# A change to a kernel

A Trainium2 kernel in raw Bass. Each change is traced through the code before it is run; then its result is given, and at the end why.

## The inputs

From the reference program:

~~~python
D_MODEL = 1024
BATCH = 1
SEQ = 256
DEPTH = 2
CHUNK = 64
HG_HEADS = 4
HG_DK = 128
HG_W = HG_HEADS * HG_DK
RET_HEADS = 4
RET_DK = 128
RET_DV = 256
RET_QK = RET_HEADS * RET_DK
RET_V = RET_HEADS * RET_DV
ML_HEADS = 4
ML_DK = 128
ML_DV = 256
ML_QK = ML_HEADS * ML_DK
ML_V = ML_HEADS * ML_DV
CONV_W = 4
D_FF = 4 * D_MODEL
EPS = 1e-6
GATE_CAP = 15.0
ROPE_BASE = 10000.0
N_EVEN = (DEPTH + 1) // 2
N_ODD = DEPTH // 2
EVEN_IN = 4 * HG_W + 2 * RET_QK + 2 * RET_V
EVEN_OUT = HG_W + RET_V
ODD_IN = 2 * ML_QK + 2 * ML_V + 2 * ML_HEADS
DEPTH_2 = 1
N_HEADS_ATTN = 8
HEAD_DIM = 64
ATTN_WIDTH = N_HEADS_ATTN * HEAD_DIM
MOBA_BLOCK = 256
MOBA_TOPK = 3
Q_CHUNK = 32
ROPE_THETA = 500000.0
ROT_DIM = HEAD_DIM // 4
CONV_WIDTH = 512
CONV_K = 3
N_BRANCH = 2
IN_COLS = 3 * ATTN_WIDTH + 3 * CONV_WIDTH + N_BRANCH * D_MODEL
N_GROUPS = 4
EXPERTS_PER_GROUP = 8
N_EXPERTS = N_GROUPS * EXPERTS_PER_GROUP
TOPK_IN_GROUP = 2
D_EXPERT = 512
MOE_BLOCK = 128
N_MOD = 6
def setup_inputs(seed=0):
    out = dict(first_inputs(seed))
    for name, value in second_inputs(seed + 1).items():
        if name != "x":
            out[name + "_2"] = value
    return out
def setup_inputs(seed=0):
    import zlib
    import numpy as np
    out = dict(_drawn_inputs(seed))
    spreads = {}
    factors = {'hg_lower_bound': 2.865,
     'od_conv_b': 6.742,
     'b_ada_2': 5.265,
     'g_norm1_2': 8.0,
     'g_norm2_2': 35.877,
     'g_q_2': 64.0,
     'g_k_2': 64.0,
     'conv_b_2': 64.0,
     'b_rg_2': 64.0,
     'b_re_2': 64.0,
     'w_pa_2': 3.709}
    for name, (base, spread) in spreads.items():
        noise = np.random.default_rng([zlib.crc32(name.encode()), seed]).standard_normal(out[name].shape)
        drawn = base * np.exp(spread * noise) if base else spread * noise
        out[name] = __import__('jax').numpy.asarray(drawn.astype(out[name].dtype))
    for name, factor in factors.items():
        out[name] = (out[name] * factor).astype(out[name].dtype)
    return out
~~~

## The kernel

This version passes the check below. Parts that the changes do not touch are left out, as marked.

~~~python
from contextlib import ExitStack
import numpy as np
import concourse.bass as bass
from concourse import mybir
F32 = mybir.dt.float32
ALU = mybir.AluOpType
ACT = mybir.ActivationFunctionType
AX = mybir.AxisListType
P = 128
T = 256
TT = T // P
D = 1024
KT = D // P
FF = 4096
EPS = 1e-6
NB = 512
CH = 64
HG_H, HG_D = 4, 128
RV_H, RV_D = 4, 256
QK = 128
AH, AD = 8, 64
NE, NG, EG, DE = 32, 4, 8, 512
GCAP = 15.0
# ... lines 24 to 46 stand in the diff
C_NEG = C_CAU + P
# ... lines 48 to 50 left out
C_ONE = C_FIRST + 8
C_PLACE = C_ONE + P
C_KEEP = C_PLACE + 64
M_LEV = 0
M_DEC = M_LEV + 8 * P
M_CS = M_DEC + 4 * 3 * P
M_END = M_CS + 4 * 64
R_G = 0
R_CW = 32
R_CB = 64
R_G1, R_G2 = 72, 80
R_CW2 = 88
R_CB2 = 100
R_C = 104
# ... lines 65 to 67 left out
Y_BLOCKS = [B_EV_OUT + EV_OUT - 1, B_MLP0 + MLP_B - 1, B_OD_OUT + OD_OUT - 1, B_MLP1 + MLP_B - 1]
NGRP = FF // NB
# ... lines 70 to 77 stand in the diff
def shape_constants():
    i = np.arange(P)
    s, t = i[:, None], i[None, :]
    keep = np.zeros((P, C_KEEP), np.float32)
# ... lines 82 to 90 left out
    half = 8
    inv = (500000.0 ** (-np.arange(0, 2 * half, 2, dtype=np.float32) / np.float32(2 * half))).astype(np.float32)
    ang = (pos[:, None] * inv[None, :]).astype(np.float32)
    for tt in range(TT):
# ... lines 95 to 107 left out
        at = M_DEC + h * 3 * P
# ... lines 109 to 114 left out
    for tt in range(TT):
# ... lines 116 to 118 left out
def block_program(nc, A, out, dump=None):
    ctx = ExitStack()
    with ctx:
        sems = {}
        def sem(name):
            if name not in sems:
                sems[name] = ctx.enter_context(nc.semaphore(name))
            return sems[name]
# ... lines 127 to 130 left out
        X = sb("x_rows", P, TT, D)
        XN = sb("xn_rows", P, TT, D)
        HT = sb("h_cols", P, KT, T)
        PR = sb("proj_rows", P, TT, 10 * NB)
        W = sb("weights", P, SLOTS, BW)
        AR = sb("arena", P, 14592)
        GA = sb("ga_rows", P, 2, D)
        CK = sb("constants", P, C_KEEP)
        GC = sb("g_cols", P, R_END)
        BC = sb("b_ada_cols", P, 48)
        MC = sb("mod_cols", P, 4, KT)
        GM = sb("gain_cols", P, 2, KT)
        ST = sb("stats", P, 256)
# ... lines 144 to 148 left out
        PS = ctx.enter_context(nc.psum_tensor("PS", [P, 8, NB], F32))
        GB = PR[:, 0, 0:D]
        def ar(at, *shape):
            n = int(np.prod(shape))
            v = AR[:, at:at + n]
            if len(shape) == 1:
                return v
            names = "abcd"[:len(shape)]
            return v.rearrange(f"p ({' '.join(names)}) -> p {' '.join(names)}",
                               **{c: k for c, k in zip(names[:-1], shape[:-1])})
        K1 = 1024
# ... lines 160 to 173 left out
        HB = ar(4 * K1, 2 * K1)
# ... lines 175 to 185 left out
        BGT = ar(9 * K1 + 16, 4, T)
        YBT = ar(10 * K1 + 16, 4, T)
        YAT = ar(11 * K1 + 16, 4, T)
        YA = ar(12 * K1 + 16, 2, 512)
        MT = ar(0, 8, T)
# ... lines 191 to 196 stand in the diff
        H2R = ar(0, TT, D)
        XG = ar(2 * K1, KT, P)
# ... lines 199 to 208 left out
        CS = ST[:, 104:112]
        IDN = CK[:, C_ID:C_ID + P]
        ONE = CK[:, C_ONE:C_ONE + P]
        def colb(ap, n):
            return ap.unsqueeze(2).to_broadcast([P, ap.shape[1], n])
# ... lines 214 to 218 left out
        def rounds(eng):
            eng.wait_ge(sem("rounds"), 1)
            return eng.value_load(RNDS[0:1, 0:1], min_val=1, max_val=T // CAP)
        def slot_of(b):
            return b % SLOTS
        def fulls(b):
            return 16 * (b // SLOTS + 1)
        def n_type(w, at):
            return w[:, bass.ds(at, NB)].rearrange("(k p) n -> p k n", p=P)
        def k_type(w, at):
            return w[bass.ds(at, NB), :].rearrange("(k p) n -> p k n", p=P)
        def wn(s):
            return W[:, s, :].rearrange("p (k n) -> p k n", k=KT)
# ... lines 232 to 235 left out
        def _(sp):
            def load(b, src):
                s = slot_of(b)
                if b >= SLOTS:
# ... lines 240 to 249 stand in the diff
                w1, w2 = A["mlp_w1"][l], A["mlp_w2"][l]
                load(base, n_type(w1, 0))
                load(base + 1, n_type(w1, NB))
                load(base + 2, k_type(w2, 0))
                with sp.Fori(0, (NGRP - 2) // 2) as i:
                    for c in range(4):
                        b = base + 3 + c
                        s = slot_of(b)
                        sp.wait_ge(sem("block_used"), i * 4 + (b - SLOTS + 1))
                        g = 1 + c // 2
# ... lines 260 to 271 stand in the diff
            for b in range(IN2):
                load(B_IN2 + b, n_type(A["w_in_2"][0], b * NB))
            load(B_PA, k_type(A["w_pa_2"][0], 0))
            load(B_PB, k_type(A["w_pb_2"][0], 0))
            for b in range(WO):
                load(B_WO + b, k_type(A["w_o_2"][0], b * NB))
            w1f = A["w1_2"][0].rearrange("e d f -> (e d) f")
# ... lines 279 to 290 stand in the diff
                        else:
# ... lines 292 to 297 stand in the diff
                  .then_inc(sem("out_stored"), 16)
            sp.wait_ge(sem("out_stored"), 32)
            if dump is not None:
                sp.dma_start(dump, X[:, :, :]).then_inc(sem("out_stored"), 16)
                sp.wait_ge(sem("out_stored"), 48)
# ... lines 303 to 320 stand in the diff
                if n >= 2:
# ... lines 322 to 344 stand in the diff
            def quad(bank, srcs):
# ... lines 346 to 348 left out
            def transpose_stream(n):
                for q in range(4):
                    tt, half = q // 2, q % 2
                    if half == 0:
                        pe.wait_ge(sem("xn_ready"), 2 * n + tt + 1)
# ... lines 354 to 397 stand in the diff
            nc.tensor.transpose(PS[:, 1, 0:48], AR[0:48, P:2 * P], IDN[0:48, 0:48])\
# ... lines 399 to 407 stand in the diff
            last.then_inc(sem("hg_qT_raw"), 1)
            proj_block(B_EV_IN + 2)
# ... lines 410 to 449 left out
            for tt in range(TT):
                for h in range(4):
# ... lines 452 to 454 left out
                    if tt:
# ... lines 456 to 462 stand in the diff
# ... lines 463 to 486 left out
            def mixed_T(srcs, evac_name, ready, base, first_bank_wait=None):
                for q, (tt, col, wv) in enumerate(srcs):
# ... lines 489 to 491 left out
                    quad(4 + q % 4, [PR[:, tt, col + j * P:col + (j + 1) * P] for j in range(4)])\
# ... lines 493 to 501 stand in the diff
            pe.wait_ge(sem("mix_T"), 6)
            for i in range(EV_OUT):
                last = out_block(B_EV_OUT + i, YT, 4 * i, i == 0, i == EV_OUT - 1)
            def mlp(l, base, norm):
                transpose_stream(norm)
                pe.wait_ge(sem("hT_ready"), 4 * norm + 4)
                def up(s, full, h):
                    pe.wait_ge(sem(f"slot{s}_full"), full)
# ... lines 510 to 516 left out
                    last.then_inc(sem("block_used"), 1)
# ... lines 518 to 529 stand in the diff
                up(slot_of(base + 1), fulls(base + 1), 1)
                down(slot_of(base + 2), fulls(base + 2), 0, H0 + 2, True, False)
                with pe.Fori(0, (NGRP - 2) // 2) as i:
                    for g in (1, 2):
                        b = base + 1 + 2 * g
                        up(slot_of(b), i * 16 + fulls(b), (g + 1) % 2)
# ... lines 536 to 546 stand in the diff
                    last = mm(PS[0:4, 7, g * T:(g + 1) * T], WG[:, k, 4 * g:4 * g + 4], HT[:, k, :],
# ... lines 548 to 552 left out
            pe.wait_ge(sem("proj_taken"), EV_IN + 2)
# ... lines 554 to 566 left out
            for h in range(4):
# ... lines 568 to 585 stand in the diff
            mixed_T([(0, 2048, 1), (1, 2048, 1), (0, 2560, 1), (1, 2560, 1)], "mix_T", "od_y", 6)
            pe.wait_ge(sem("mix_T"), 10)
            for i in range(OD_OUT):
# ... lines 589 to 598 stand in the diff
# ... lines 599 to 637 left out
            for tt in range(TT):
                quad(4 + tt, [YA[:, tt, j * P:(j + 1) * P] for j in range(4)]).then_inc(sem("ya_T_raw"), 1)
            pe.wait_ge(sem("ya_T"), 2)
            pe.wait_ge(sem("proj_taken"), E0 + IN2)
            out_block(B_PA, YAT, 0, True, True)
            pe.wait_ge(sem("yb_ready"), 1)
            out_block(B_PB, YBT, 0, True, True, bank=4)
            pe.wait_ge(sem("merged"), 1)
            for q in range(4):
                tt, half = q // 2, q % 2
# ... lines 648 to 653 left out
            pe.wait_ge(sem("hT_ready"), 24)
# ... lines 655 to 702 left out
                    last.then_inc(sem("block_used"), 2)
# ... lines 704 to 732 left out
                last.then_inc(sem("block_used"), 2)
            with pe.Fori(0, n_rounds) as r:
                pe.wait_ge(sem("ex_places"), r * PAIRS + 1)
# ... lines 736 to 740 left out
                pe.wait_ge(sem("ex_y0"), r * PAIRS + PAIRS)
                pe.wait_ge(sem("ex_y1"), r * PAIRS + PAIRS)
                pe.wait_ge(sem("ex_swT"), r * PAIRS + PAIRS)
# ... lines 744 to 750 stand in the diff
            chain = [0]
            def link(ins):
                chain[0] += 1
                ins.then_inc(sem("act_step"), 1)
                act.wait_ge(sem("act_step"), chain[0])
            n_proj = [0]
            def evac(cols, func, scale=1.0):
                n = n_proj[0]
                act.wait_ge(sem("block_used"), PROJ_BLOCKS[n] + 1)
                src = PS[:, 2 * (n % 2):2 * (n % 2) + 2, :]
                a(PR[:, :, cols:cols + NB], src, func, scale=scale).then_inc(sem("proj_taken"), 1)
                n_proj[0] += 1
# ... lines 763 to 770 stand in the diff
            ):
                for i in range(2):
                    ld("rows_in", AR[at + 8 * i:at + 8 * i + 8, 0:P], src[i])
            ld("rows_in", AR[R_CW:R_CW + 32, 0:P], A["od_conv_w"][0].rearrange("j (k p) -> (j k) p", p=P))
            ld("rows_in", AR[R_CB:R_CB + 8, 0:P], A["od_conv_b"].rearrange("a (k p) -> (a k) p", p=P))
            ld("rows_in", AR[R_G1:R_G1 + 8, 0:P], A["g_norm1_2"].rearrange("a (k p) -> (a k) p", p=P))
            ld("rows_in", AR[R_G2:R_G2 + 8, 0:P], A["g_norm2_2"].rearrange("a (k p) -> (a k) p", p=P))
            ld("rows_in", AR[R_CW2:R_CW2 + 12, 0:P], A["conv_w_2"][0].rearrange("j (k p) -> (j k) p", p=P))
            ld("rows_in", AR[R_CB2:R_CB2 + 4, 0:P], A["conv_b_2"].rearrange("a (k p) -> (a k) p", p=P))
            ld("rows_in", AR[R_C:R_C + 8, 0:P], A["c_2"].rearrange("a (k p) -> (a k) p", p=P))
            ld("rows_in", AR[0:48, P:2 * P], A["b_ada_2"].rearrange("a (k p) -> (a k) p", p=P))
            ld("lb_in", LB, A["hg_lower_bound"].partition_broadcast(P))
            ld("mix_in", MX, A["mix"])
            ld("head_in", HN[:, 0:128], A["ev_hg_norm_g"][0].partition_broadcast(P))
            ld("head_in", HN[:, 128:384], A["ev_ret_norm_g"][0].partition_broadcast(P))
# ... lines 786 to 793 left out
            ld("router_in", WR[:, :, NG:NG + NE], A["w_re_2"][0].rearrange("(k p) n -> p k n", p=P))
# ... lines 795 to 800 stand in the diff
            a(CS, GC[:, R_C:R_C + 8], ACT.Silu).then_inc(sem("c_silu"), 1)
# ... lines 802 to 845 left out
            def relus(l, base, i, g):
                h = g % 2
                for j in range(2):
                    if j == 0:
                        act.wait_ge(sem("hid_raw"), i * 2 + (NGRP * l + g + 1))
                    else:
                        act.wait_ge(sem("block_used"), i * 4 + (base + max(1, 2 * g)))
# ... lines 853 to 860 left out
# ... lines 861 to 871 stand in the diff
# ... lines 872 to 923 left out
            for h in range(AH):
                a(AS[:, h, 0:P], AS[:, h, 0:P], ACT.Exp, bias=ST[:, 32 + h:33 + h], scale=AD ** -0.5,
                  accum_out=ST[:, 48 + h:49 + h]).then_inc(sem("at_exp"), 1)
                a(AS[:, h, P:3 * P], AS[:, h, P:3 * P], ACT.Exp, bias=ST[:, 40 + h:41 + h], scale=AD ** -0.5,
                  accum_out=ST[:, 56 + h:57 + h]).then_inc(sem("at_exp"), 1)
# ... lines 929 to 938 left out
            for q in range(4):
                tt, half = q // 2, q % 2
# ... lines 941 to 946 stand in the diff
# ... lines 947 to 951 left out
            n_rounds = rounds(act)
# ... lines 953 to 956 left out
                act.wait_ge(sem("block_used"), n * 6 + (B_MOE + 2))
# ... lines 958 to 970 left out
        def _(dve):
            v = nc.vector
            chain = [0]
            def link(ins):
                chain[0] += 1
                ins.then_inc(sem("dve_step"), 1)
                dve.wait_ge(sem("dve_step"), chain[0])
            def tell(ins, name, value):
# ... lines 979 to 998 stand in the diff
                    tt, half = q // 2, q % 2
                    dve.wait_ge(sem("xT_ready"), 4 * n + q + 1)
# ... lines 1001 to 1027 stand in the diff
                for tt in range(TT):
# ... lines 1029 to 1035 stand in the diff
            link(v.tensor_tensor(BO, BO, LB[:, 2, :], ALU.max))
# ... lines 1037 to 1043 left out
            dve.wait_ge(sem("proj_taken"), 2)
# ... lines 1045 to 1104 left out
            dve.wait_ge(sem("proj_taken"), 6)
# ... lines 1106 to 1124 left out
            dve.wait_ge(sem("proj_taken"), 4)
# ... lines 1126 to 1128 left out
            dve.sem_inc(sem("hg_y"), 1)
            for h in range(4):
# ... lines 1131 to 1150 stand in the diff
            head_norm(PS[:, 0:4, :].rearrange("p b (h d) -> p (b h) d", h=2),
# ... lines 1152 to 1155 left out
            def hidden(l, i, g):
                h = g % 2
                for j in range(2):
# ... lines 1159 to 1172 stand in the diff
            tell(v.memset(CRv[:, :, 0:3], 0.0), "pad", 1)
# ... lines 1174 to 1198 left out
            dve.sem_inc(sem("wexp_in"), 1)
            dve.wait_ge(sem("wexp"), 1)
# ... lines 1201 to 1214 stand in the diff
            link(v.reciprocal(ST[:, 128:136], ST[:, 128:136]))
# ... lines 1216 to 1218 left out
            dve.sem_inc(sem("ml_taken"), 1)
            dve.wait_ge(sem("ml_sq"), 1)
            gate = [PR[:, tt, 2048:3072].rearrange("p (h d) -> p h d", h=4) for tt in range(TT)]
            dve.wait_ge(sem("proj_taken"), EV_IN + OD_IN)
# ... lines 1223 to 1225 left out
            residual(2)
# ... lines 1227 to 1239 stand in the diff
                for i in range(2):
# ... lines 1241 to 1254 left out
            dve.wait_ge(sem("proj_taken"), E0 + 6)
# ... lines 1256 to 1282 left out
            dve.wait_ge(sem("block_used"), B_PA + 1)
            ga, gb = PR[:, :, 3072:4096], PR[:, :, 4096:5120]
            dve.wait_ge(sem("proj_taken"), E0 + 10)
# ... lines 1286 to 1288 left out
            dve.wait_ge(sem("block_used"), B_PB + 1)
            for tt in range(TT):
                y = PS[:, 4 + 2 * tt:6 + 2 * tt, :].rearrange("p a b -> p (a b)")
# ... lines 1292 to 1306 stand in the diff
            link(v.tensor_tensor(L, PS[:, 4, 0:128].rearrange("p (t n) -> p t n", t=2)[:, :, 0:NG + NE],
                                 midb(RB[:, :], TT), ALU.add))
            dve.sem_inc(sem("router_taken"), 1)
# ... lines 1310 to 1361 left out
            dve.sem_inc(sem("rounds"), 1)
# ... lines 1363 to 1375 left out
            def pair(n, i, last_pair):
                dve.wait_ge(sem("ex_silu"), n + 1)
                dve.wait_ge(sem("block_used"), n * 6 + (B_MOE + 4))
# ... lines 1379 to 1387 left out
                dve.wait_ge(sem("block_used"), n * 6 + (B_MOE + 6))
                v.tensor_copy(YSB[:, NB:D], PS[:, 7, :]).then_inc(sem("ex_y1"), 1)
            with dve.Fori(0, n_rounds) as r:
# ... lines 1391 to 1393 left out
                with dve.Fori(0, PAIRS - 1) as i:
                    pair(r * PAIRS + i, i, False)
# ... lines 1396 to 1402 stand in the diff
       "w_pb_2", "w_o_2", "w_rg_2", "b_rg_2", "w_re_2", "b_re_2", "w1_2", "w3_2", "w2_2"]
def kernel(**inputs):
# ... lines 1405 to 1407 left out
    keep, mix = shape_constants()
    arrays, A = {}, {}
# ... lines 1410 to 1418 left out
~~~

## The check

Each version is built for the chip and then run in the instruction-level simulator with its race detector on. The run must end, and the outputs must be finite and agree with the reference within bounds. A version can fail by a data race, a semaphore race, a deadlock, NaN or inf, wrong values, a read of memory that it has not written, or a refusal by the build. The simulator fills memory that was never written with NaN and refuses most reads of bytes that still belong to an earlier tile.

## Change 1, to the kernel above

~~~diff
--- before.py
+++ after.py
@@ -24,23 +24,22 @@
 SLOTS = 4
 BW = 4096
 BIG = 1.0e30
-EV_IN, ADA_A, EV_OUT = 10, 6, 3
+EV_IN, EV_OUT = 10, 3
 MLP_B = 2 * (FF // NB)
-OD_IN, ADA_B, OD_OUT = 6, 6, 2
+OD_IN, OD_OUT = 6, 2
 IN2, PA, PB, WO = 10, 1, 1, 2
 B_EV_IN = 0
-B_ADA_A = B_EV_IN + EV_IN
-B_EV_OUT = B_ADA_A + ADA_A
+B_EV_OUT = B_EV_IN + EV_IN
 B_MLP0 = B_EV_OUT + EV_OUT
 B_OD_IN = B_MLP0 + MLP_B
-B_ADA_B = B_OD_IN + OD_IN
-B_OD_OUT = B_ADA_B + ADA_B
+B_OD_OUT = B_OD_IN + OD_IN
 B_MLP1 = B_OD_OUT + OD_OUT
 B_IN2 = B_MLP1 + MLP_B
 B_PA = B_IN2 + IN2
 B_PB = B_PA + PA
 B_WO = B_PB + PB
 B_MOE = B_WO + WO
+ADA = 6
 C_ID = 0
 C_TRI = C_ID + P
 C_CAU = C_TRI + P
@@ -70,8 +69,6 @@
 CAP = 64
 PAIRS = NE // 2
 SLOT_MOE = (4, 5, 3, 0, 1, 2)
-def ada_block(j):
-    return B_ADA_A + j if j < ADA_A else B_ADA_B + j - ADA_A
 def moe_fulls(c):
     s = SLOT_MOE[c]
     return len([b for b in range(B_MOE) if b % SLOTS == s]) if s < SLOTS else 0
@@ -191,6 +188,8 @@
         H1 = [ar(i * K1, 4, T) for i in range(2)]
         HR = [ar(2 * K1 + 512 * i, 2, T) for i in range(4)]
         PRF = PR[:, :, :].rearrange("p a b -> p (a b)")
+        AW = [PRF[:, 2 * K1 + x * BW:2 * K1 + (x + 1) * BW].rearrange("p (k n) -> p k n", k=KT) for x in range(2)]
+        AC = ar(4 * K1, ADA, NB)
         CWC = ar(8 * K1, TT, NE)
         SEL = ar(8 * K1 + 64, TT, NE)
         RK = ar(8 * K1 + 128, TT, NE)
@@ -240,10 +239,12 @@
                     sp.wait_ge(sem("block_used"), b - SLOTS + 1)
                 sp.dma_start(W[:, s, :].rearrange("p (k n) -> p k n", n=src.shape[2]), src)\
                   .then_inc(sem(f"slot{s}_full"), 16)
+            xv = A["x"][0].rearrange("(t p) n -> p t n", p=P)
+            for tt in range(TT):
+                sp.dma_start(X[:, tt, :], xv[:, tt, :]).then_inc(sem(f"x{tt}_in"), 16)
+            sp.dma_start(CK[:, :], A["keep"]).then_inc(sem("const_in"), 16)
             for b in range(EV_IN):
                 load(B_EV_IN + b, n_type(A["ev_w_in"][0], b * NB))
-            for b in range(ADA_A):
-                load(B_ADA_A + b, n_type(A["w_ada_2"][0], b * NB))
             for b in range(EV_OUT):
                 load(B_EV_OUT + b, k_type(A["ev_w_out"][0], b * NB))
             def mlp_loads(l, base):
@@ -260,12 +261,14 @@
                         src = n_type(w1, i * (2 * NB) + (g + 1) * NB) if c % 2 == 0 else k_type(w2, i * (2 * NB) + g * NB)
                         sp.dma_start(W[:, s, :].rearrange("p (k n) -> p k n", n=src.shape[2]), src)\
                           .then_inc(sem(f"slot{s}_full"), 16)
+                    for x in range(2):
+                        sp.wait_ge(sem("ada_free"), i * 2 + (ADA * l + x + 1))
+                        sp.dma_start(AW[x], n_type(A["w_ada_2"][0], i * (2 * NB) + (ADA * l + x) * NB))\
+                          .then_inc(sem(f"ada{x}_full"), 16)
                 load(base + MLP_B - 1, k_type(w2, (NGRP - 1) * NB))
             mlp_loads(0, B_MLP0)
             for b in range(OD_IN):
                 load(B_OD_IN + b, n_type(A["od_w_in"][0], b * NB))
-            for b in range(ADA_B):
-                load(B_ADA_B + b, n_type(A["w_ada_2"][0], (ADA_A + b) * NB))
             for b in range(OD_OUT):
                 load(B_OD_OUT + b, k_type(A["od_w_out"][0], b * NB))
             mlp_loads(1, B_MLP1)
@@ -279,12 +282,11 @@
             w3f = A["w3_2"][0].rearrange("e d f -> (e d) f")
             w2f = A["w2_2"][0].rearrange("e d f -> (e d) f")
             sp.wait_ge(sem("mg_T"), 4)
-            n_rounds = rounds(sp)
-            with sp.Fori(0, n_rounds) as r:
+            def round_loads(before):
                 with sp.Fori(0, PAIRS) as i:
                     for c in range(6):
                         kind, x = c // 2, c % 2
-                        sp.wait_ge(sem("block_used"), r * (6 * PAIRS) + i * 6 + (B_MOE + c - 5))
+                        sp.wait_ge(sem("block_used"), before + i * 6 + (B_MOE + c - 5))
                         if kind < 2:
                             w = (w1f, w3f)[kind]
                             src = w[bass.ds(i * (2 * D) + x * D, D), :].rearrange("(k p) n -> p k n", p=P)
@@ -292,6 +294,11 @@
                             src = w2f[bass.ds(i * (2 * DE) + x * DE, DE), :].rearrange("(k p) n -> p k n", p=P)
                         sp.dma_start(moe_slot(c).rearrange("p (k n) -> p k n", n=src.shape[2]), src)\
                           .then_inc(sem(f"slot{SLOT_MOE[c]}_full"), 16)
+            round_loads(0)
+            n_rounds = rounds(sp)
+            with sp.If(n_rounds > 1):
+                with sp.Fori(1, n_rounds) as r:
+                    round_loads(r * (6 * PAIRS))
             for tt in range(TT):
                 sp.wait_ge(sem("x_final"), tt + 1)
                 sp.dma_start(out[0].rearrange("(t p) n -> p t n", p=P)[:, tt, :], X[:, tt, :])\
@@ -303,18 +310,27 @@
         @block.gpsimd
         def _(pool):
             powers = [0]
-            def power(a, b):
+            def power(a, b, n, name, count):
                 powers[0] += 1
+                pool.wait_ge(sem(name), count)
+                nc.gpsimd.tensor_scalar(ST[:, a:b], ST[:, a:b], 1.0 / n, EPS, ALU.mult, ALU.add)\
+                    .then_inc(sem("mean_ready"), 1)
                 pool.wait_ge(sem("mean_ready"), powers[0])
                 nc.gpsimd.tensor_tensor(ST[:, a:b], ST[:, a:b], ST[:, 192:192 + b - a], ALU.pow)\
                     .then_inc(sem("rstd_ready"), 1)
+            def norm_powers(n):
+                for tt in range(TT):
+                    power(tt, tt + 1, D, "x_sq", 2 * n + tt + 1)
+            def y_powers(r):
+                for tt in range(TT):
+                    power(2 + tt, 3 + tt, D, "y_sq", 2 * r + tt + 1)
             def gains(r, name, count):
                 pool.wait_ge(sem(name), count)
                 nc.gpsimd.dma_start(GB, A["norm_g"][r // 2, 1 + 2 * (r % 2)].partition_broadcast(P))\
                     .then_inc(sem("gain_in"), 16)
             nc.gpsimd.memset(ST[:, 192:224], -0.5).then_inc(sem("half_ready"), 1)
             pool.wait_ge(sem("half_ready"), 1)
-            power(0, 2)
+            norm_powers(0)
             pool.wait_ge(sem("hg_kT"), 2)
             for n in range(8):
                 pool.wait_ge(sem("hg_exp"), n + 1)
@@ -322,23 +338,23 @@
                     pool.wait_ge(sem("hg_prod"), n)
                 nc.gpsimd.tensor_tensor(KS[n % 2], KTT, EX[n % 2].rearrange("p (a b) -> p a b", a=4),
                                         ALU.mult).then_inc(sem("hg_ks"), 1)
-            power(16, 24)
-            power(16, 24)
+            power(16, 24, HG_D, "sums_ready", 1)
+            power(16, 24, RV_D, "sums_ready", 2)
             gains(0, "mix_T", 6)
-            power(2, 4)
+            y_powers(0)
+            norm_powers(1)
             gains(1, "res_done", 1)
-            power(0, 2)
-            power(2, 4)
-            power(0, 2)
-            power(16, 24)
+            y_powers(1)
+            norm_powers(2)
+            power(16, 24, RV_D, "sums_ready", 3)
             gains(2, "mix_T", 10)
-            power(2, 4)
+            y_powers(2)
+            norm_powers(3)
             gains(3, "res_done", 3)
-            power(0, 2)
-            power(2, 4)
-            power(0, 2)
-            power(128, 160)
-            power(0, 2)
+            y_powers(3)
+            norm_powers(4)
+            power(128, 160, AD, "sums_ready", 4)
+            norm_powers(5)
         @block.tensor
         def _(pe):
             mm = nc.tensor.matmul
@@ -354,44 +370,40 @@
                     quad(4 + q, [XN[:, tt, (4 * half + j) * P:(4 * half + j + 1) * P] for j in range(4)])\
                         .then_inc(sem("xT_ready"), 1)
             proj_n = [0]
-            def proj_block(b):
+            def proj_block(b, norm=None):
                 s, n = slot_of(b), proj_n[0]
                 pe.wait_ge(sem(f"slot{s}_full"), fulls(b))
                 if n >= 2:
                     pe.wait_ge(sem("proj_taken"), n - 1)
                 for tt in range(TT):
+                    if norm is not None:
+                        pe.wait_ge(sem("hT_ready"), 4 * norm + 2 * tt + 2)
                     for k in range(KT):
                         last = mm(PS[:, 2 * (n % 2) + tt, :], HT[:, k, tt * P:(tt + 1) * P], wn(s)[:, k, :],
                                   start=(k == 0), stop=(k == KT - 1))
                 last.then_inc(sem("block_used"), 1)
                 proj_n[0] += 1
-            def ada(j):
-                b = ada_block(j)
-                s, bank = slot_of(b), 2 * (j % 2)
-                pe.wait_ge(sem(f"slot{s}_full"), fulls(b))
-                if j >= 2:
-                    pe.wait_ge(sem("ada_taken"), j - 1)
-                if j // 2 in (2, 5):
-                    for k in range(KT):
-                        last = mm(PS[:, bank, :], CS[:, k:k + 1].to_broadcast([P, P]), wn(s)[:, k, :],
-                                  start=(k == 0), stop=(k == KT - 1))
-                else:
+            def modulation(l):
+                pe.wait_ge(sem("ada_sum"), ADA * (l + 1))
+                for j in range(4):
                     for n in range(4):
-                        for k in range(KT):
-                            last = mm(PS[:, bank, n:n + 1], wn(s)[:, k, n * P:(n + 1) * P], CS[:, k:k + 1],
-                                      start=(k == 0), stop=(k == KT - 1))
-                last.then_inc(sem("block_used"), 1)
+                        mm(PS[:, 4, 4 * j + n:4 * j + n + 1], AC[:, j, n * P:(n + 1) * P], ONE[:, 0:1],
+                           start=True, stop=True)
+                for j in range(2):
+                    last = mm(PS[:, 6 + j, :], ONE, AC[:, 4 + j, :], start=True, stop=True)
+                last.then_inc(sem("mod_raw"), 1)
             def out_block(b, lhs, k0, first, last_k, bank=0):
                 s = slot_of(b)
                 pe.wait_ge(sem(f"slot{s}_full"), fulls(b))
-                for kk in range(4):
-                    for tt in range(TT):
+                for tt in range(TT):
+                    for kk in range(4):
                         for n in range(2):
                             last = mm(PS[:, bank + 2 * tt + n, :], lhs[:, k0 + kk, tt * P:(tt + 1) * P],
                                       wk(s)[:, kk, n * NB:(n + 1) * NB],
                                       start=(first and kk == 0), stop=(last_k and kk == 3))
+                    if last_k and tt == 0:
+                        last.then_inc(sem("y_tile0"), 1)
                 last.then_inc(sem("block_used"), 1)
-                return last
             pe.wait_ge(sem("rows_in"), 16 * 12)
             pe.wait_ge(sem("const_in"), 16)
             nc.tensor.transpose(PS[:, 0, 0:R_END], AR[0:R_END, 0:P], IDN[0:R_END, 0:R_END])
@@ -399,9 +411,8 @@
                 .then_inc(sem("cols_ready"), 1)
             transpose_stream(0)
             pe.wait_ge(sem("cols_taken"), 1)
-            pe.wait_ge(sem("hT_ready"), 4)
             for b in range(2):
-                proj_block(B_EV_IN + b)
+                proj_block(B_EV_IN + b, 0 if b == 0 else None)
             pe.wait_ge(sem("proj_taken"), 1)
             for tt in range(TT):
                 last = quad(4 + tt, [PR[:, tt, h * P:(h + 1) * P] for h in range(4)])
@@ -456,7 +467,6 @@
                         last = mm(o, S01[:, h, :], PR[:, 0, 2 * NB + h * P:2 * NB + (h + 1) * P],
                                   start=False, stop=True)
             last.then_inc(sem("hg_out"), 1)
-            pe.wait_ge(sem("c_silu"), 1)
             def retention():
                 pe.wait_ge(sem("rope_done"), 1)
                 pe.wait_ge(sem("hg_y"), 1)
@@ -493,9 +503,6 @@
                         .then_inc(sem(evac_name + "_raw"), 1)
             retention()
             pe.wait_ge(sem("proj_taken"), EV_IN)
-            for j in range(ADA_A):
-                ada(j)
-            pe.wait_ge(sem("ada_taken"), ADA_A)
             values(3072, "ret_p", "ret_out")
             mixed_T([(0, 1536, 1), (1, 1536, 1), (0, 4096, 2), (1, 4096, 2), (0, 4608, 2), (1, 4608, 2)],
                     "mix_T", "ev_y", 0)
@@ -518,12 +525,14 @@
                 def down(s, full, h, hid, start, stop):
                     pe.wait_ge(sem(f"slot{s}_full"), full)
                     pe.wait_ge(sem("hid_ready"), hid)
-                    for kk in range(4):
-                        for tt in range(TT):
+                    for tt in range(TT):
+                        for kk in range(4):
                             for n in range(2):
                                 last = mm(PS[:, 2 * tt + n, :], H1[h][:, kk, tt * P:(tt + 1) * P],
                                           wk(s)[:, kk, n * NB:(n + 1) * NB],
                                           start=(start and kk == 0), stop=(stop and kk == 3))
+                        if stop and tt == 0:
+                            last.then_inc(sem("y_tile0"), 1)
                     last.then_inc(sem("block_used"), 1)
                 H0 = l * 2 * NGRP
                 up(slot_of(base), fulls(base), 0)
@@ -536,11 +545,11 @@
                         down(slot_of(b + 1), i * 16 + fulls(b + 1), g % 2, i * 4 + (H0 + 2 * g + 2), False, False)
                 b = base + MLP_B - 1
                 down(slot_of(b), fulls(b), (NGRP - 1) % 2, H0 + 2 * NGRP, False, True)
+                modulation(l)
             mlp(0, B_MLP0, 1)
             transpose_stream(2)
-            pe.wait_ge(sem("hT_ready"), 12)
             for b in range(2):
-                proj_block(B_OD_IN + b)
+                proj_block(B_OD_IN + b, 2 if b == 0 else None)
             pe.wait_ge(sem("gate_in"), 48)
             for g in range(2):
                 for k in range(KT):
@@ -568,18 +577,13 @@
                 last = mm(PS[:, 5 + h // 2, (h % 2) * T:(h % 2 + 1) * T], CK[0:4, C_SEL + h * P:C_SEL + (h + 1) * P],
                           GR[:, 4, :], start=True, stop=True)
             last.then_inc(sem("mrow_raw"), 1)
-            pe.wait_ge(sem("proj_taken"), EV_IN + OD_IN)
-            for j in range(ADA_A, ADA_A + ADA_B // 2):
-                ada(j)
             pe.wait_ge(sem("conv_done"), 1)
             pe.wait_ge(sem("wexp_in"), 1)
             for h in range(4):
                 mm(PS[:, 4 + h, 0:T], CT[:, 4 + h, 0:P], CT[:, h, 0:T], start=True, stop=True)
                 mm(PS[:, 4 + h, T:T + P], CT[:, 4 + h, P:T], CT[:, h, P:T], start=True, stop=True)\
                     .then_inc(sem("ml_s"), 1)
-            for j in range(ADA_A + ADA_B // 2, ADA_A + ADA_B):
-                ada(j)
-            pe.wait_ge(sem("ada_taken"), ADA_A + ADA_B)
+            pe.wait_ge(sem("proj_taken"), EV_IN + OD_IN)
             pe.wait_ge(sem("ml_p"), 4)
             values(1024, "ml_p", "ml_out", dens=PS[:, 4, 0:8])
             pe.wait_ge(sem("ml_taken"), 1)
@@ -589,10 +593,9 @@
                 out_block(B_OD_OUT + i, YT, 4 * i, i == 0, i == OD_OUT - 1)
             mlp(1, B_MLP1, 3)
             transpose_stream(4)
-            pe.wait_ge(sem("hT_ready"), 20)
             E0 = EV_IN + OD_IN
             for b in range(6):
-                proj_block(B_IN2 + b)
+                proj_block(B_IN2 + b, 4 if b == 0 else None)
             pe.wait_ge(sem("qk_ready"), 1)
             for q in range(4):
                 tt, half = q // 2, q % 2
@@ -744,7 +747,8 @@
                 scatter()
             for bank in range(4):
                 last = mm(PS[:, bank, :], ZERO[:, 0:P], ZERO, start=False, stop=True, skip_group_check=True)
-            last.then_inc(sem("moe_rows"), 1)
+                if bank % 2:
+                    last.then_inc(sem("moe_rows"), 1)
         @block.scalar
         def _(act):
             a = nc.scalar.activation
@@ -763,8 +767,6 @@
                 act.wait_ge(sem("proj_taken"), n + 1)
             def ld(name, dst, src):
                 nc.scalar.dma_start(dst, src).then_inc(sem(name), 16)
-            ld("x_in", X[:, :, :], A["x"][0].rearrange("(t p) n -> p t n", p=P))
-            ld("const_in", CK[:, :], A["keep"])
             for at, src in (
                 (R_G, A["norm_g"][0, 0:3:2, :].rearrange("i (k p) -> i k p", p=P)),
                 (R_G + 16, A["norm_g"][1, 0:3:2, :].rearrange("i (k p) -> i k p", p=P)),
@@ -795,6 +797,14 @@
             ld("gate_in", WG[:, :, :], A["od_w_in"][0, :, 6 * NB:6 * NB + 8].rearrange("(k p) n -> p k n", p=P))
             for g in range(2):
                 ld("gate_in", G4[:, g:g + 1], A["od_gate_b"][0, g].rearrange("(h a) -> h a", a=1))
+            def stream_squares(n):
+                for tt in range(TT):
+                    if n == 0:
+                        act.wait_ge(sem(f"x{tt}_in"), 16)
+                    else:
+                        act.wait_ge(sem("x_new"), 2 * (n - 1) + tt + 1)
+                    a(XN[:, tt, :], X[:, tt, :], ACT.Square, accum_out=ST[:, tt:tt + 1]).then_inc(sem("x_sq"), 1)
+            stream_squares(0)
             act.wait_ge(sem("cols_ready"), 1)
             link(a(GC[:, :], PS[:, 0, 0:R_END], ACT.Copy))
             a(BC[:, :], PS[:, 1, 0:48], ACT.Copy).then_inc(sem("cols_taken"), 1)
@@ -861,11 +871,15 @@
             n_y = [0]
             def y_square():
                 n = n_y[0]
-                act.wait_ge(sem("block_used"), Y_BLOCKS[n] + 1)
-                for tt in range(TT):
+                for tt in range(TT):
+                    if tt == 0:
+                        act.wait_ge(sem("y_tile0"), n + 1)
+                    else:
+                        act.wait_ge(sem("block_used"), Y_BLOCKS[n] + 1)
                     a(XN[:, tt, :].rearrange("p (a b) -> p a b", a=2), PS[:, 2 * tt:2 * tt + 2, :], ACT.Square,
                       accum_out=ST[:, 2 + tt:3 + tt]).then_inc(sem("y_sq"), 1)
                 n_y[0] += 1
+                stream_squares(n_y[0])
             y_square()
             mlp(0, B_MLP0)
             y_square()
@@ -941,6 +955,7 @@
                 act.wait_ge(sem("mg_T_raw"), q + 1)
                 a(MT[:, 4 * half:4 * half + 4, tt * P:(tt + 1) * P],
                   PS[:, 4 + q, :].rearrange("p (h t) -> p h t", h=4), ACT.Copy).then_inc(sem("mg_T"), 1)
+            stream_squares(5)
             for q in range(4):
                 tt, half = q // 2, q % 2
                 act.wait_ge(sem("h2_raw"), q + 1)
@@ -979,20 +994,16 @@
                 ins.then_inc(sem(name), 1)
                 dve.wait_ge(sem(name), value)
             rstd_n = [0]
-            def rstd(dst, src, n):
+            def rstd():
                 rstd_n[0] += 1
-                v.tensor_scalar(dst, src, 1.0 / n, EPS, ALU.mult, ALU.add).then_inc(sem("mean_ready"), 1)
                 dve.wait_ge(sem("rstd_ready"), rstd_n[0])
             norm_n = [0]
             def norm(gain, shift=None):
                 n = norm_n[0]
                 for tt in range(TT):
-                    link(v.tensor_tensor_reduce(XN[:, tt, :], X[:, tt, :], X[:, tt, :], 1.0, 0.0,
-                                                ALU.mult, ALU.add, ST[:, tt:tt + 1]))
-                rstd(ST[:, 0:2], ST[:, 0:2], D)
-                for tt in range(TT):
-                    tell(v.tensor_scalar(XN[:, tt, :], X[:, tt, :], ST[:, tt:tt + 1], None, ALU.mult),
-                         "xn_ready", 2 * n + tt + 1)
+                    rstd()
+                    v.tensor_scalar(XN[:, tt, :], X[:, tt, :], ST[:, tt:tt + 1], None, ALU.mult)\
+                        .then_inc(sem("xn_ready"), 1)
                 if n == 0:
                     dve.wait_ge(sem("cols_taken"), 1)
                 for q in range(4):
@@ -1001,27 +1012,34 @@
                     dst = HT[:, 4 * half:4 * half + 4, tt * P:(tt + 1) * P]
                     src = PS[:, 4 + q, :].rearrange("p (k t) -> p k t", k=4)
                     if shift is None:
-                        tell(v.tensor_tensor(dst, src, colb(gain[:, 4 * half:4 * half + 4], P), ALU.mult),
-                             "hT_ready", 4 * n + q + 1)
+                        v.tensor_tensor(dst, src, colb(gain[:, 4 * half:4 * half + 4], P), ALU.mult)\
+                            .then_inc(sem("hT_ready"), 1)
                     else:
                         link(v.tensor_tensor(dst, src, colb(gain[:, 4 * half:4 * half + 4], P), ALU.mult))
-                        tell(v.tensor_tensor(dst, dst, colb(shift[:, 4 * half:4 * half + 4], P), ALU.add),
-                             "hT_ready", 4 * n + q + 1)
+                        v.tensor_tensor(dst, dst, colb(shift[:, 4 * half:4 * half + 4], P), ALU.add)\
+                            .then_inc(sem("hT_ready"), 1)
                 norm_n[0] += 1
             def residual(r):
-                dve.wait_ge(sem("y_sq"), 2 * r + 2)
                 dve.wait_ge(sem("gain_in"), 16 * (r + 1))
-                rstd(ST[:, 2:4], ST[:, 2:4], D)
-                for tt in range(TT):
+                for tt in range(TT):
+                    rstd()
                     y = PS[:, 2 * tt:2 * tt + 2, :]
                     xn = XN[:, tt, :].rearrange("p (a b) -> p a b", a=2)
                     link(v.scalar_tensor_tensor(xn, y, ST[:, 2 + tt:3 + tt],
                                                 GB.rearrange("p (a b) -> p a b", a=2), ALU.mult, ALU.mult))
-                    link(v.tensor_tensor(X[:, tt, :], X[:, tt, :], XN[:, tt, :], ALU.add))
+                    tell(v.tensor_tensor(X[:, tt, :], X[:, tt, :], XN[:, tt, :], ALU.add), "x_new", 2 * r + tt + 1)
                 dve.sem_inc(sem("res_done"), 1)
+            def modulation(l):
+                dve.wait_ge(sem("mod_raw"), l + 1)
+                link(v.tensor_tensor(MC[:, 2 * l:2 * l + 2, :].rearrange("p a b -> p (a b)"), PS[:, 4, 0:16],
+                                     BC[:, 24 * l:24 * l + 16], ALU.add))
+                if l == 0:
+                    dve.wait_ge(sem("ga_in"), 32)
+                ga = GA[:, l, :].rearrange("p (a b) -> p a b", a=2)
+                link(v.tensor_tensor(ga, ga, PS[:, 6:8, :], ALU.add))
             def head_norm(src, sq, groups, width, g, gate, tmp, name, value):
-                link(v.tensor_reduce(ST[:, 16:16 + groups], sq, AX.X, ALU.add))
-                rstd(ST[:, 16:16 + groups], ST[:, 16:16 + groups], width)
+                v.tensor_reduce(ST[:, 16:16 + groups], sq, AX.X, ALU.add).then_inc(sem("sums_ready"), 1)
+                rstd()
                 link(v.tensor_tensor(tmp, src, colb(ST[:, 16:16 + groups], width), ALU.mult))
                 link(v.tensor_tensor(tmp, tmp, midb(g, groups), ALU.mult))
                 half = groups // 2
@@ -1029,7 +1047,7 @@
                     tell(v.tensor_tensor(gate[tt], gate[tt], tmp[:, tt * half:(tt + 1) * half, :], ALU.mult),
                          name + "_half", 2 * (value - 1) + tt + 1)
                 dve.sem_inc(sem(name), 1)
-            dve.wait_ge(sem("x_in"), 16)
+            dve.sem_inc(sem("ada_free"), 2)
             norm(GC[:, R_G:R_G + 8])
             dve.wait_ge(sem("lb_in"), 16)
             link(v.tensor_tensor(BO, LB[:, 0, :], LB[:, 1, :], ALU.max))
@@ -1131,20 +1149,6 @@
                 dve.wait_ge(sem("ret_s"), h + 1)
                 tell(v.tensor_tensor(PT[:, h, :], PS[:, 4 + h, 0:3 * P],
                                      MX[:, M_DEC + h * 3 * P:M_DEC + (h + 1) * 3 * P], ALU.mult), "ret_p", h + 1)
-            def ada_take(j):
-                kind, half = j // 2, j % 2
-                dve.wait_ge(sem("block_used"), ada_block(j) + 1)
-                if kind in (2, 5):
-                    dve.wait_ge(sem("ga_in"), 32)
-                    g = GA[:, kind // 3, half * NB:(half + 1) * NB]
-                    tell(v.tensor_tensor(g, g, PS[:, 2 * (j % 2), :], ALU.add), "ada_taken", j + 1)
-                else:
-                    c = (0, 1, None, 2, 3)[kind]
-                    tell(v.tensor_tensor(MC[:, c, 4 * half:4 * half + 4], PS[:, 2 * (j % 2), 0:4],
-                                         BC[:, 8 * kind + 4 * half:8 * kind + 4 * half + 4], ALU.add),
-                         "ada_taken", j + 1)
-            for j in range(ADA_A):
-                ada_take(j)
             dve.wait_ge(sem("ret_sq"), 1)
             gate = [PR[:, tt, 4096:5120].rearrange("p (h d) -> p h d", h=4) for tt in range(TT)]
             dve.wait_ge(sem("proj_taken"), 10)
@@ -1159,14 +1163,29 @@
                     dve.wait_ge(sem("hid_relu"), i * 4 + (2 * NGRP * l + 2 * g + j + 1))
                     v.tensor_tensor(H1[h][:, 2 * j:2 * j + 2, :], HR[2 * h + j], HR[2 * h + j], ALU.mult)\
                         .then_inc(sem("hid_ready"), 1)
+            def ada_sums(l, i, x):
+                j = i * 2 + (ADA * l + x)
+                dve.wait_ge(sem(f"ada{x}_full"), i * 16 + 16 * (ADA // 2 * l + 1))
+                acc = AC[:, bass.ds(i * 2 + x, 1), :].rearrange("p a b -> p (a b)")
+                v.tensor_scalar(acc, AW[x][:, 0, :], CS[:, 0:1], None, ALU.mult).then_inc(sem("ada_step"), 1)
+                for k in range(1, KT):
+                    dve.wait_ge(sem("ada_step"), j * (KT - 1) + k)
+                    v.scalar_tensor_tensor(acc, AW[x][:, k, :], CS[:, k:k + 1], acc, ALU.mult, ALU.add)\
+                        .then_inc(sem("ada_step" if k < KT - 1 else "ada_sum"), 1)
+                dve.wait_ge(sem("ada_sum"), j + 1)
+                dve.sem_inc(sem("ada_free"), 1)
             def mlp(l):
+                if l == 0:
+                    dve.wait_ge(sem("c_silu"), 1)
                 for g in (0, 1):
                     hidden(l, 0, g)
                 with dve.Fori(0, (NGRP - 2) // 2) as i:
                     for g in (2, 3):
                         hidden(l, i, g)
+                        ada_sums(l, i, g - 2)
             mlp(0)
             residual(1)
+            modulation(0)
             norm(GC[:, R_G + 16:R_G + 24])
             dve.wait_ge(sem("gate_in"), 48)
             tell(v.tensor_scalar(G4[:, 2:4], G4[:, 0:2], 1.0 / GCAP, None, ALU.mult), "gate_b", 1)
@@ -1201,14 +1220,10 @@
             for at in (0, T):
                 link(v.tensor_tensor(HBW[:, :, at:at + P], HBW[:, :, at:at + P],
                                      midb(CK[:, C_CAU:C_CAU + P], 4), ALU.mult))
-            for j in range(ADA_A, ADA_A + ADA_B // 2):
-                ada_take(j)
             for h in range(4):
                 dve.wait_ge(sem("ml_s"), h + 1)
                 tell(v.scalar_tensor_tensor(PT[:, h, :], PS[:, 4 + h, 0:3 * P], QK ** -0.5, HBW[:, h, :],
                                             ALU.mult, ALU.mult), "ml_p", h + 1)
-            for j in range(ADA_A + ADA_B // 2, ADA_A + ADA_B):
-                ada_take(j)
             dve.wait_ge(sem("ml_out"), 1)
             link(v.scalar_tensor_tensor(ST[:, 128:136], PS[:, 4, 0:8], -1.0, ST[:, 120:128], ALU.mult, ALU.max))
             link(v.tensor_tensor(ST[:, 128:136], PS[:, 4, 0:8], ST[:, 128:136], ALU.max))
@@ -1227,13 +1242,15 @@
             norm(GC[:, R_G + 24:R_G + 32])
             mlp(1)
             residual(3)
+            modulation(1)
             for i in range(2):
                 link(v.scalar_tensor_tensor(GM[:, i, :], MC[:, 2 * i + 1, :], 1.0,
                                             GC[:, (R_G1, R_G2)[i]:(R_G1, R_G2)[i] + 8], ALU.add, ALU.mult))
             norm(GM[:, 0, :], MC[:, 0, :])
             dve.wait_ge(sem("qk_sq"), 1)
-            link(v.tensor_reduce(ST[:, 128:160], HB.rearrange("p (g d) -> p g d", d=AD), AX.X, ALU.add))
-            rstd(ST[:, 128:160], ST[:, 128:160], AD)
+            v.tensor_reduce(ST[:, 128:160], HB.rearrange("p (g d) -> p g d", d=AD), AX.X, ALU.add)\
+                .then_inc(sem("sums_ready"), 1)
+            rstd()
             for tt in range(TT):
                 qk = PR[:, tt, 0:1024].rearrange("p (g d) -> p g d", d=AD)
                 link(v.tensor_tensor(qk, qk, colb(ST[:, 128 + 16 * tt:144 + 16 * tt], AD), ALU.mult))
@@ -1292,15 +1309,14 @@
                 link(v.tensor_tensor(gb[:, tt, :], gb[:, tt, :], y, ALU.mult))
                 link(v.tensor_tensor(ga[:, tt, :], ga[:, tt, :], gb[:, tt, :], ALU.add))
             dve.sem_inc(sem("merged"), 1)
-            def gated_residual(i, name, value):
-                dve.wait_ge(sem(name), value)
-                for tt in range(TT):
+            def gated_residual(i, waits):
+                for tt in range(TT):
+                    dve.wait_ge(sem(waits[tt][0]), waits[tt][1])
                     y = PS[:, 2 * tt:2 * tt + 2, :].rearrange("p a b -> p (a b)")
                     link(v.tensor_tensor(XN[:, tt, :], y, GA[:, i, :], ALU.mult))
-                    link(v.tensor_tensor(X[:, tt, :], X[:, tt, :], XN[:, tt, :], ALU.add))
-                    if i:
-                        dve.sem_inc(sem("x_final"), 1)
-            gated_residual(0, "block_used", B_WO + WO)
+                    tell(v.tensor_tensor(X[:, tt, :], X[:, tt, :], XN[:, tt, :], ALU.add),
+                         ("x_new", "x_final")[i], (9, 1)[i] + tt)
+            gated_residual(0, (("y_tile0", 5), ("block_used", B_WO + WO)))
             norm(GM[:, 1, :], MC[:, 2, :])
             dve.wait_ge(sem("router_raw"), 1)
             L = ar(8 * K1 + 512, TT, NG + NE)
@@ -1396,7 +1412,7 @@
                 pair(r * PAIRS + (PAIRS - 1), PAIRS - 1, True)
                 v.tensor_scalar(RK, RK, -float(CAP), None, ALU.add).then_inc(sem("next_places"), 1)
                 dve.wait_ge(sem("next_places"), r + 1)
-            gated_residual(1, "moe_rows", 1)
+            gated_residual(1, (("moe_rows", 1), ("moe_rows", 2)))
 _IN = ["x", "norm_g", "hg_lower_bound", "ev_w_in", "ev_hg_norm_g", "ev_ret_norm_g", "ev_w_out", "od_w_in",
        "od_conv_w", "od_conv_b", "od_gate_b", "od_ml_norm_g", "od_w_out", "mlp_w1", "mlp_w2", "c_2", "w_ada_2",
        "b_ada_2", "g_norm1_2", "g_norm2_2", "w_in_2", "g_q_2", "g_k_2", "conv_w_2", "conv_b_2", "w_pa_2",
~~~

### Trace

**Step 1. Inventory, in diff order.**
- Constants: both ADA groups leave the weight stream. B_EV_OUT=10, B_MLP0=13, B_OD_IN=29, B_OD_OUT=35, B_MLP1=37, B_IN2=53, B_PA=63, B_PB=64, B_WO=65, B_MOE=67.
- Views: AW[0], AW[1] over PR; AC in the arena.
- SP: x and constant loads, AW loads inside both MLP loops (`ada_free`, `ada0_full`, `ada1_full`), `round_loads(0)` ahead of `rounds(sp)`, and an If.
- Pool: mean and power together, per tile; `x_sq`, `y_sq`, `sums_ready`.
- PE: split `hT_ready` waits, `modulation` on banks 4, 6, 7, tile-major `out_block` and `down` with `y_tile0`, `ada` removed, `moe_rows` twice.
- ACT: `stream_squares`, and `y_square` per tile.
- DVE: `rstd`, `norm`, `residual`, `modulation`, `ada_sums`, `gated_residual` with new waits.

**Step 2. Does the slot arithmetic survive?** Old B_MOE was 79, new is 67. Both are 3 mod 4, so `SLOT_MOE = (4, 5, 3, 0, 1, 2)` still continues the ring. MLP loops step four blocks and 16 per slot, so residues hold. PROJ_BLOCKS is in left-out lines.

**Step 3. AW placement.** AW[0] is PRF 2048..6143, AW[1] is 6144..10239, and PR holds 10240. GB is 0..1023, so the gain DMA is disjoint. Could the first AW load hit PR while mixed_T still reads it, given `dve.sem_inc(sem("ada_free"), 2)` at the start? Before it, SP at i=0, c=3 waits `block_used` >= 13+6-3 = 16, so down of group 0 is complete. PE completes matmuls in order, which puts mixed_T behind, and the DVE reached `hidden` only after its gate reads. The order is real.

**Step 4. ada counters.** For l=0 the SP waits are 1,2 (i=0), 3,4 (i=1), 5,6 (i=2). The DVE gives 2+j+1 after sum j, so reload i=1,x=0 needs sum 0. For l=1, i=0, x=0 waits 7, which is sum 4, the last user of AW[0]; x=1 waits 8. `ada0_full` waits are 16,32,48, then 64,80,96. `ada_step` gains 1+6=7 per j, and k waits j*7+k: for j=0, values 1..7; for j=11, 78..84. These agree.

**Step 5. Can the loops deadlock?** DVE i=0 runs hidden(2), which needs block base+3, issued before the AW loads. The AW load needs block base+2 used, which needs only group 0 on the DVE. At i=1 the c=3 wait needs down of group 2, whose hidden is already done. The last trip has the same shape. No cycle.

**Step 6. The modulation values.** Blocks 0..3 of AC go to columns 4j+n, matching MC flattened as (2,8) and `BC[:, 24 * l:24 * l + 16]`. Blocks 4,5 go to GA[l]. The 12 blocks times 512 columns equal 6144. ONE's contents are in left-out lines. AC is arena 4096..7167, above HR, which ends at 4095. Each bank 4 product has start and stop, so clearing bits harms no accumulation.

**Step 7. Banks 4, 6, 7 in modulation.** The last down waits `hid_ready` H0+16, so every relu has read its bank. The following `transpose_stream` waits `xn_ready`, and the DVE runs `modulation(l)`, linked, before `norm`. Ordered.

**Step 8. Square passes over XN and ST.** `x_new` takes 1..8 from residual(0..3) and 9,10 from the gated one. `stream_squares(n)` waits 2(n-1)+tt+1, giving 9,10 at n=5. DVE `norm` writes XN[tt] only after `rstd_ready`, which follows Pool, which follows `x_sq`. Pool waits on its own `mean_ready` between its two instructions, as the Trainium skill's GPSIMD Engine Reference asks where cores might differ. Power order matches DVE rstd order: residual tiles, then norm tiles.

**Step 9. The tile signal.** The increment is:
`if last_k and tt == 0: last.then_inc(sem("y_tile0"), 1)`.
The signature is `out_block(b, lhs, k0, first, last_k, bank=0)`. Do only residual outputs raise it? Count by hand:
- last EV_OUT block: 1
- mlp 0 final down: 2
- last OD_OUT block: 3
- mlp 1 final down: 4
- `out_block(B_PA, YAT, 0, True, True)`: last_k is True, so 5
- `out_block(B_PB, YBT, 0, True, True, bank=4)`: 6
- last WO block: 7, its call being in left-out lines.

`y_square` waits 1..4, which are right. But `gated_residual(0, (("y_tile0", 5), ...))` waits 5, which the PA projection already supplies.

**Step 10. Does something else hold the DVE back?** Before this call the DVE waited `block_used` B_PA+1 and B_PB+1, then did `dve.sem_inc(sem("merged"), 1)`. By then `y_tile0` is 6. The wait of 5 passes at once. The DVE reads `PS[:, 0:2, :]` into XN[:,0,:] and adds to X[:,0,:]. Banks 0 and 1 still hold the PA output. PE, released by `merged`, makes four quads of transposes, waits for their evacuation, and issues the WO matmuls into banks 0..3. The first accesses of banks 0 and 1 by WO have no wait on this DVE read, and the read has no wait on WO. The printed lines give no edge either way. `x_new` 9 leads to ACT and Pool, and not to PE before the WO matmuls. The skill's PSUM page says the chip does not arbitrate such a pair and raises a collision for the same bank and quadrant. Even where the times miss, tile 0 receives the wrong operand, though an unordered pair remains.

**Step 11. Remaining places.** `moe_rows` rises after bank 1 and after bank 3, so waits 1 and 2 fit. Split `hT_ready` waits 4*norm+2 and 4*norm+4 match quad order. `round_loads(0)` starts after `mg_T` 4; where slots 4 and 5 lie is in left-out lines, so it is not judged.

**Step 12. Weighing.** The new ada path and early squares close. The decisive fault is the count 5 on `y_tile0`, which PA already meets, leaving the DVE reads of banks 0 and 1 unordered with the WO writes. It exists on every schedule. With the race detector on, the forecast is a data race in PSUM, reported ahead of the wrong values it would also cause.

Verdict before the run: it fails with a data race (chance of passing: 3 in 100).

### Result

The version failed with a data race.

~~~text
PsumBankConflict: PSUM bank conflict (core 0): PE WRITE(PS) and the earlier DVE READ(PS) both use PSUM bank 0, partitions 0-31, and nothing orders them: the earlier instruction is DVE instruction #384 and engine PE is only synchronized with DVE instructions through #383.
Prior Instruction I-3936 : DVE TensorTensor wait:S[y_tile0]>=5 out=[dt.float32@xn_rows_set:[[2048, 128], [1, 1024]]] in=[dt.float32@PS_set:[[4096, 128], [1, 1024]], dt.float32@ga_rows_set:[[2048, 128], [1, 1024]]] op=AluOpType.mult  update:S[dve_step]++1
Current Instruction I-2170 :  PE Matmult wait:S[slot1_full]>=272 out=[dt.float32@PS_set:[[4096, 128], [1, 512]]] in=[dt.float32@weights_set+4096:[[16384, 128], [1, 512]], dt.float32@arena_set:[[14592, 128], [1, 128]]] start_tensor_calc=True stop_tensor_calc=False tile_size=(128, 128) tile_position=(0, 0) 
~~~

## Trying a fix

Steps 9 and 10 found this. DVE #384 is the product that waits `y_tile0` >= 5; the PE write's `slot1_full` >= 272 is `fulls(65)`, the first WO block. The PA and PB projections supply counts 5 and 6, so the WO tile needs 7.

~~~diff
--- before.py
+++ after.py
@@ -1317,5 +1317,5 @@
                     tell(v.tensor_tensor(X[:, tt, :], X[:, tt, :], XN[:, tt, :], ALU.add),
                          ("x_new", "x_final")[i], (9, 1)[i] + tt)
-            gated_residual(0, (("y_tile0", 5), ("block_used", B_WO + WO)))
+            gated_residual(0, (("y_tile0", 7), ("block_used", B_WO + WO)))
             norm(GM[:, 1, :], MC[:, 2, :])
             dve.wait_ge(sem("router_raw"), 1)
~~~

Count 7 comes from the last WO block after its tile 0 products, so the read of banks 0 and 1 follows their WO writes, and that block's remaining writes use banks 2 and 3. The seventh increment rests on a left-out call, likely with `last_k` true at the last block; otherwise a deadlock follows. The early `round_loads(0)` into slots 4 and 5 could hide a second race. A pass is still more likely than not. Chance of passing: 75 in 100.

The patched version passed the check.

The pass confirms that count 7 is reached and that the race on bank 0 is gone; the patched version was not run on a chip. The patch cures the fault and keeps the early read of tile 0, giving up no part of the change. The try guessed at the left-out WO call, and the pass fits that guess. No second race showed behind `round_loads(0)`. The printed code shows no other wait to mend.

## Why change 1 failed

The rule is the one in the message: two engines on the same bank and partitions need an order between them. A wait for at least a count names no particular caller of `out_block`. It is met by whichever calls raised the count first.

Before the change, `gated_residual` waited for `block_used` B_WO + WO, which the final WO block supplies, so both tiles were read after its writes.

A chip would be harmed too (not run): tile 0 would be built from something other than the finished WO sum. The PSUM page adds that overlapping accesses to one bank and quadrant raise an error and corrupt reads.

The trace in hindsight. The forecast was right. Step 9 decided it by counting the callers of `out_block`, and step 10 held in showing that no other wait kept the DVE back. Steps 2, 6, 9 and 11 left points to omitted lines: PROJ_BLOCKS, the contents of ONE, the WO call and slots 4 and 5. The patched version keeps all of those parts, and the ada, early-square and `moe_rows` paths as well, and it passes, which suggests that they hold in the simulator. It passes with 7 as the count, which fits step 9's reading of the unseen call. The wrong tile 0 values named as a second effect go with the same repair.

To carry over. When a helper gains a semaphore increment under a condition such as `last_k`, list every caller that meets the condition and recount the absolute values waited for. Then check whether an earlier caller already supplies the value that a wait relies on.
